# A change to a kernel

A Trainium2 kernel in Tile. Each change is traced through the code before it is run; then its result is given, and at the end why.

## The inputs

From the reference program:

~~~python
D_MODEL = 2048
BATCH = 1
SEQ = 512
DEPTH = 1
HEAD_DIM = 128
FOX_HEADS = 8
RET_HEADS = 8
FOX_WIDTH = FOX_HEADS * HEAD_DIM
RET_WIDTH = RET_HEADS * HEAD_DIM
N_BRANCH = 2
Q_BLOCK = 128
RET_CHUNK = 128
N_GROUPS = 4
EXPERTS_PER_GROUP = 8
N_EXPERTS = N_GROUPS * EXPERTS_PER_GROUP
TOP_K = 2
D_EXPERT = 512
EXPERT_BLOCK = 128
ROPE_BASE = 10000.0
EPS = 1e-6
IN_WIDTH = 3 * FOX_WIDTH + FOX_HEADS + 4 * RET_WIDTH + N_BRANCH * D_MODEL
kernel_name = 'fox_retnet_hier_moe_block'
_drawn_inputs = setup_inputs
def setup_inputs(seed: int = 0) -> dict:
    key = jax.random.key(seed)
    ks = jax.random.split(key, 20)
    f32 = jnp.float32
    nrm = lambda k, shape, scale: jax.random.normal(k, shape, f32) * scale
    x = jax.random.normal(ks[0], (BATCH, SEQ, D_MODEL), f32)
    offsets = jax.random.randint(ks[1], (BATCH, 1), 0, 1024, dtype=jnp.int32)
    positions = offsets + jnp.arange(SEQ, dtype=jnp.int32)[None, :]
    return {
        'x': x,
        'positions': positions,
        'norm_mix_w': 1.0 + nrm(ks[2], (DEPTH, D_MODEL), 0.02),
        'w_in': nrm(ks[3], (DEPTH, D_MODEL, IN_WIDTH), D_MODEL ** -0.5),
        'fox_b_f': 2.0 + nrm(ks[4], (DEPTH, FOX_HEADS), 0.1),
        'ret_gn_w': 1.0 + nrm(ks[5], (DEPTH, RET_WIDTH), 0.02),
        'w_branch': nrm(ks[6], (DEPTH, N_BRANCH, FOX_WIDTH, D_MODEL), FOX_WIDTH ** -0.5),
        'b_gate': nrm(ks[7], (DEPTH, N_BRANCH, D_MODEL), 0.01),
        'w_out': nrm(ks[8], (DEPTH, D_MODEL, D_MODEL), D_MODEL ** -0.5),
        'norm_ffn_w': 1.0 + nrm(ks[9], (DEPTH, D_MODEL), 0.02),
        'w_router_group': nrm(ks[10], (DEPTH, D_MODEL, N_GROUPS), D_MODEL ** -0.5),
        'b_router_group': nrm(ks[11], (DEPTH, N_GROUPS), 0.01),
        'w_router_expert': nrm(ks[12], (DEPTH, D_MODEL, N_EXPERTS), D_MODEL ** -0.5),
        'b_router_expert': nrm(ks[13], (DEPTH, N_EXPERTS), 0.01),
        'w1': nrm(ks[14], (DEPTH, N_EXPERTS, D_MODEL, D_EXPERT), D_MODEL ** -0.5),
        'w3': nrm(ks[15], (DEPTH, N_EXPERTS, D_MODEL, D_EXPERT), D_MODEL ** -0.5),
        'w2': nrm(ks[16], (DEPTH, N_EXPERTS, D_EXPERT, D_MODEL), D_EXPERT ** -0.5),
        'norm_final_w': 1.0 + nrm(ks[17], (D_MODEL,), 0.02),
    }
def setup_inputs(seed=0):
    import zlib
    import numpy as np
    out = dict(_drawn_inputs(seed))
    spreads = {}
    factors = {'ret_gn_w': 4.189,
     'b_gate': 8.0,
     'b_router_group': 22.255,
     'b_router_expert': 4.861,
     'norm_final_w': 7.997,
     'fox_b_f': 3.283,
     'norm_ffn_w': 3.441}
    for name, (base, spread) in spreads.items():
        noise = np.random.default_rng([zlib.crc32(name.encode()), seed]).standard_normal(out[name].shape)
        drawn = base * np.exp(spread * noise) if base else spread * noise
        out[name] = jnp.asarray(drawn.astype(out[name].dtype))
    for name, factor in factors.items():
        out[name] = (out[name] * factor).astype(out[name].dtype)
    return out
~~~

## The kernel

This version passes the check below. Parts that the changes do not touch are left out, as marked.

~~~python
import itertools
import math
from contextlib import ExitStack
import concourse.bass as bass
import concourse.tile as tile
from concourse import mybir
from concourse.bass import ds, IndirectOffsetOnAxis
from concourse.masks import make_identity
from concourse._compat import with_exitstack
F32 = mybir.dt.float32
F32R = mybir.dt.float32r
BF = mybir.dt.bfloat16
I32 = mybir.dt.int32
AF = mybir.ActivationFunctionType
OP = mybir.AluOpType
AX = mybir.AxisListType
PSUM = bass.MemoryType.PSUM
DRAM = bass.MemoryType.DRAM
P = 128
D = 2048
T = 512
NT = T // P
KT = D // P
H = 8
NG = 4
EPG = 8
NE = 32
DE = 512
SLOTS = 64
MAXBLK = 15
EPS = 1e-6
NEG = -1e30
ROPE_BASE = 10000.0
def units_a():
    u = []
    for q in range(2):
        u += [("fv", q, g) for g in range(4)]
# ... lines 38 to 49 left out
class Stream:
    def __init__(self, tc, raw, split):
        self.tc, self.nc, self.raw, self.split = tc, tc.nc, raw, split
        self.src, self.cur, self.half = None, None, 2
    def first(self, src):
        self.cur, self.half = self.raw.tile([P, 2, 2048], F32, name="wraw"), 0
        self.src = src
    def unit(self, src_of=None, after=None, whole=False):
        nc = self.nc
        if self.half == 2:
            self.cur, self.half = self.raw.tile([P, 2, 2048], F32, name="wraw"), 0
            nc.sync.dma_start(self.cur, src_of())
        w = self.cur[:, self.half, :]
        if whole:
            self.half += 1
            return w, None
        hl = self.split.tile([P, 2, 2048], F32R, name="whl")
        hi, lo = hl[:, 0], hl[:, 1]
        n = 2048
        if after is not None:
            with self.tc.issue_after(after[0]), self.tc.issue_after(after[1]):
                nc.scalar.copy(hi, w)
                nc.vector.tensor_sub(lo, w, hi.bitcast(F32))
            self.half += 1
            return hi, lo
        if self.src is not None:
            n = 512 if self.half == 0 else 2048
        for q in range(2048 // n):
            c = slice(q * n, (q + 1) * n)
            if self.src is not None:
                nc.sync.dma_start(w[:, c], self.src[:, self.half, c])
                if n < 2048:
                    self.fill(q)
            nc.scalar.copy(hi[:, c], w[:, c])
            nc.vector.tensor_sub(lo[:, c], w[:, c], hi[:, c].bitcast(F32))
        self.half += 1
        if self.half == 2:
            self.src = None
        return hi, lo
def bcast_rows(src, off, n):
    return bass.AP(tensor=src.tensor, offset=src.offset + off, ap=[[0, P], [1, n]])
def rsqrt(nc, pool, v, n):
    t = pool.tile([P, n], F32, name="rs_t")
    w = pool.tile([P, n], F32, name="rs_w")
# ... lines 94 to 96 left out
    for _ in range(3):
        if n == 1:
            nc.vector.scalar_tensor_tensor(t, w, v, w, op0=OP.mult, op1=OP.mult)
        else:
            nc.vector.tensor_mul(t, w, w)
            nc.vector.tensor_mul(t, t, v)
# ... lines 103 to 106 left out
def hybrid_block(ctx, tc, a, out):
    nc = tc.nc
    order = units_a()
    pool = lambda name, bufs=1, **k: tc.tile_pool(name=name, bufs=bufs, **k)
    hold = lambda name, bufs=1, **k: ctx.enter_context(pool(name, bufs, **k))
    def b3(ap, *shape):
        return ap.to_broadcast([P] + list(shape))
    ctx.enter_context(tc.manual_schedule(engines={mybir.EngineType.SP}))
    consts = hold("consts")
    small = hold("small", 3)
    dram = hold("dram", 1, space=DRAM)
    raw = hold("raw", 2)
    split = hold("split", 2)
    stream = Stream(tc, raw, split)
    pos = [0]
    def unit(kind, i, g=0, after=None):
        assert order[pos[0]] == (kind, i, g), (order[pos[0]], kind, i, g)
        k = pos[0]
        pos[0] += 1
        if k == 0:
            stream.first(a["wA"][0].rearrange("p (u n) -> p u n", u=2))
        return stream.unit(lambda: a["wA"][k // 2].rearrange("p (u n) -> p u n", u=2), after)
    nmw = consts.tile([P, KT], F32, name="nmw")
    nc.sync.dma_start(nmw, a["norm_mix_w"])
    ident = consts.tile([P, P], F32, name="ident")
    make_identity(nc, ident)
    nfw = consts.tile([P, KT], F32, name="nfw")
    nc.gpsimd.dma_start(nfw, a["norm_ffn_w"])
    NR = NG + NE
    gates_d = [[dram.tile([P, T], F32, name=f"gate{n}_{j}") for j in range(KT)] for n in range(2)]
    c_d = dram.tile([H, T], F32, name="c_d")
    ybuf = dram.tile([2 * T, D], F32, name="ybuf")
    scL = ExitStack()
    xin = scL.enter_context(pool("xload", 3, side="right"))
    scO = ExitStack()
    vp = scO.enter_context(pool("v", 8, reuse_waits="tile"))
    scX = ExitStack()
    xp = scX.enter_context(pool("xn", 1))
    xh = xp.tile([P, KT, T], F32R, name="xh")
    xl = xp.tile([P, KT, T], F32R, name="xl")
# ... lines 147 to 150 left out
    scT = ExitStack()
    ca = scT.enter_context(pool("ca", 1, reuse_waits="tile"))
    at = scT.enter_context(pool("at", 2, reuse_waits="tile"))
    def work(name, shape=(P, T), dtype=F32):
        return at.tile(list(shape), dtype, name=name, tag="work", bufs=6)
    rcol = ca.tile([P, NT], F32, name="rcol")
    rrow = ca.tile([P, T], F32, name="rrow")
    xts = {}
    def load_x(g, part=None):
        if g not in xts:
            xts[g] = xin.tile([P, 4, T], F32, name="xt")
        xt = xts[g]
        parts = range(4) if part is None else (part,)
        nc.sync.dma_start(xt[:, parts[0]:parts[-1] + 1], a["xT"][:, 4 * g + parts[0]:4 * g + parts[-1] + 1])
        for kk in parts:
            k = 4 * g + kk
            nc.scalar.activation(xh[:, k], xt[:, kk], AF.Copy, scale=nmw[:, k:k + 1])
            nc.vector.scalar_tensor_tensor(xl[:, k], xt[:, kk], nmw[:, k:k + 1], xh[:, k].bitcast(F32),
                                           op0=OP.mult, op1=OP.subtract)
    stream.fill = lambda q: load_x(0, q)
    def inv_rms():
        ss = small.tile([P, NT], F32, name="ss4")
        for t in range(NT):
            xt = xin.tile([P, D], F32, name="xt")
            nc.sync.dma_start(xt, a["x"][t * P:(t + 1) * P])
            nc.scalar.activation(xt, xt, AF.Square, accum_out=ss[:, t:t + 1])
        nc.vector.tensor_scalar(ss, ss, 1.0 / D, EPS, op0=OP.mult, op1=OP.add)
        nc.vector.tensor_copy(rcol, rsqrt(nc, small, ss, NT))
        rr = psT.tile([P, NT, P], F32, name="pt")
        for t in range(NT):
            nc.tensor.matmul(rr[:, t], rcol[:, t:t + 1].to_broadcast([P, P]), ident, start=True, stop=True)
        nc.scalar.copy(rrow, rr.rearrange("p a b -> p (a b)"))
    def proj_T(kind, i):
        hi, lo = unit(kind, i)
        acc = pj.tile([P, T], F32, name="acc")
        for k in range(KT):
            wh, wl = hi[:, k * P:(k + 1) * P], lo[:, k * P:(k + 1) * P]
            nc.tensor.matmul(acc, wh, xh[:, k], start=(k == 0), stop=False)
            nc.tensor.matmul(acc, wh, xl[:, k], start=False, stop=False)
            nc.tensor.matmul(acc, wl, xh[:, k], start=False, stop=(k == KT - 1))
        return acc
    def proj_V(kind, q):
        v = [vp.tile([P, T], F32, name="v") for _ in range(NT)]
        accs = [pj.tile([P, T], F32, name="acc") for _ in range(NT)]
# ... lines 195 to 212 left out
    cq = ca.tile([P, NT, H], F32, name="cq")
    def decay():
        wf = xin.tile([P, KT, H], F32, name="wf", bufs=1)
        nc.gpsimd.dma_start(wf, a["w_f"])
        wfs = xin.tile([P, KT, 40], F32R, name="wfs", bufs=1)
# ... lines 218 to 222 left out
        acc = pj.tile([P, T], F32, name="acc")
# ... lines 224 to 226 left out
        bf = ca.tile([H, 1], F32, name="bf")
# ... lines 228 to 243 left out
        pt = psT.tile([P, 4, P], F32, name="pt")
# ... lines 245 to 247 left out
    zero = at.tile([P, P], F32, name="zero", bufs=1)
    nc.gpsimd.memset(zero, 0.0)
    def fox_head(h, v):
        acc = proj_T("fq", h)
        qT = at.tile([P, T], F32, name="qT")
        nc.vector.scalar_tensor_tensor(qT, acc, 1.0 / math.sqrt(P), rrow, op0=OP.mult, op1=OP.mult)
        acc = proj_T("fk", h)
        kT = at.tile([P, T], F32, name="kT")
        nc.vector.tensor_mul(kT, acc, rrow)
        ck = at.tile([P, T], F32, name="ck", bufs=1)
        nc.gpsimd.dma_start(ck, bcast_rows(c_d, h * T, T))
        po = psT.tile([P, 4, P], F32, name="pt")
        hs = slice((h % 4) * P, (h % 4 + 1) * P)
        for t in range(NT):
            n = (t + 1) * P
            ts_ = slice(t * P, n)
            S = psS.tile([P, T], F32, name="S")
# ... lines 265 to 270 left out
            mx = small.tile([P, 1], F32, name="mx")
            nc.vector.reduce_max(mx, s[:, :n], axis=AX.X)
            nm = small.tile([P, 1], F32, name="nm")
            nc.vector.tensor_scalar_mul(nm, mx, -1.0)
            sm = small.tile([P, 1], F32, name="sm")
            nc.scalar.activation(s[:, :n], s[:, :n], AF.Exp, bias=nm, accum_out=sm)
            rs = small.tile([P, 1], F32, name="rs")
            nc.vector.reciprocal(rs, sm)
            nc.vector.tensor_scalar_mul(s[:, :n], s[:, :n], rs)
            pp = psS.tile([P, T], F32, name="S")
# ... lines 281 to 291 left out
    def rope_tables():
        cst = ca.tile([P, 2], F32, name="cst")
# ... lines 294 to 297 left out
        kk = work("kk")
        cos = ca.tile([P, T], F32, name="cos")
        sin = ca.tile([P, T], F32, name="sin")
# ... lines 301 to 303 left out
        nc.vector.tensor_scalar(kk, kk, 12582912.0, None, op0=OP.subtract)
# ... lines 305 to 316 left out
    def rotate(acc, cos, sin, name):
        sw = work("sw")
        nc.scalar.copy(sw[0:64], acc[64:128])
        nc.scalar.copy(sw[64:128], acc[0:64])
        r = at.tile([P, T], F32, name=name)
        nc.vector.tensor_mul(r, acc, cos)
        nc.gpsimd.tensor_mul(sw, sw, sin)
        nc.vector.tensor_add(r, r, sw)
        return r
    def ret_head(h, v, cos, sin, gnw):
        qr = rotate(proj_T("rq", h), cos, sin, "qT")
        kr = rotate(proj_T("rk", h), cos, sin, "kT")
        acc = proj_T("rg", h)
# ... lines 330 to 334 left out
        dec = at.tile([P, T], F32, name="ck", bufs=1)
        nc.gpsimd.dma_start(dec, a["decay"][h])
        W = []
        for j in range(NT):
            n = T - j * P
            S = psS.tile([P, T], F32, name="S")
# ... lines 341 to 344 left out
        po = psT.tile([P, 4, P], F32, name="pt")
# ... lines 346 to 350 left out
        st = small.tile([P, NT, 6], F32, name="st")
        mv = small.tile([P, NT, 2], F32, name="mv")
# ... lines 353 to 355 left out
        ve = small.tile([P, NT], F32, name="ve")
        nc.vector.tensor_scalar(ve, mv[:, :, 1], EPS, None, op0=OP.add)
        r = rsqrt(nc, small, ve, NT)
        on = work("on", (P, NT, P))
# ... lines 360 to 362 left out
        pp = psS.tile([P, T], F32, name="S")
# ... lines 364 to 368 left out
    scA = ExitStack()
    o_pool = scA.enter_context(pool("oT", 1, side="right", reuse_waits="tile"))
    oT = [o_pool.tile([P, T], F32, name=f"oT{i}") for i in range(2 * H)]
    for q in range(2):
# ... lines 373 to 377 left out
    gnw = ca.tile([P, H], F32, name="gnw")
# ... lines 379 to 383 left out
    bg = ca.tile([P, 2, KT], F32, name="bg")
# ... lines 385 to 393 left out
    def split_o(pl, tag, i):
        oh.append(pl.tile([P, T], F32R, name=f"oh{i}", tag=tag))
        ol.append(pl.tile([P, T], F32R, name=f"ol{i}", tag=tag))
        hi = nc.scalar.copy(oh[i], oT[i])
        lo = nc.vector.tensor_sub(ol[i], oT[i], oh[i].bitcast(F32))
        return lo.ins, hi.ins
# ... lines 400 to 402 left out
    scX.close()
    os_pool = scO.enter_context(pool("os", 2 * (2 * H - NT), reuse_waits="tile"))
    done = []
    for i in range(NT, 2 * H):
        done.append(split_o(os_pool, "os", i))
    scA.close()
    scM = ExitStack()
    mp = scM.enter_context(pool("mT", 1, side="right", reuse_waits="tile"))
    mh = [mp.tile([P, T], F32R, name=f"mh{j}") for j in range(KT)]
    ml = [mp.tile([P, T], F32R, name=f"ml{j}") for j in range(KT)]
    with pool("mtmp", 2, reuse_waits="tile") as mt:
        for j in range(KT):
            hi, lo = unit("br", j, after=done[3] if j == 1 else None)
            gs, bs = [], []
            for n in range(2):
                g = mt.tile([P, T], F32, name=f"g{n}")
                nc.gpsimd.dma_start(g, gates_d[n][j])
                gs.append(g)
                b = pj.tile([P, T], F32, name="acc")
# ... lines 422 to 433 left out
    scO.close()
    hp = hold("h3", 1, reuse_waits="tile")
    h3 = [hp.tile([P, NT, D], BF, name=f"h3_{i}") for i in range(3)]
    rp = [hold("route", 1, reuse_waits="tile")]
    ones = rp[0].tile([P, P], BF, name="ones")
    nc.gpsimd.memset(ones, 1.0)
    upper = rp[0].tile([P, P], BF, name="upper")
    nc.gpsimd.affine_select(upper, ones, pattern=[[1, P]], compare_op=OP.is_gt, fill=0.0, base=0,
                            channel_multiplier=-1)
    slot1 = rp[0].tile([P, 2, SLOTS], F32, name="slot1")
    nc.gpsimd.iota(slot1, pattern=[[0, 2], [1, SLOTS]], base=1, channel_multiplier=0,
                   allow_small_or_imprecise_dtypes=True)
    rev = rp[0].tile([P, EPG], F32, name="rev")
    nc.gpsimd.iota(rev, pattern=[[-1, EPG]], base=EPG, channel_multiplier=0,
                   allow_small_or_imprecise_dtypes=True)
    br = rp[0].tile([P, NR], F32, name="br")
    nc.gpsimd.dma_start(br, bcast_rows(a["b_router"], 0, NR))
    tok2 = rp[0].tile([P, NT], F32, name="tok2")
    nc.gpsimd.iota(tok2, pattern=[[2 * P, NT]], base=0, channel_multiplier=0,
                   allow_small_or_imprecise_dtypes=True)
    par2 = rp[0].tile([P, NT], F32, name="par2")
    nc.gpsimd.iota(par2, pattern=[[0, NT]], base=0, channel_multiplier=2,
                   allow_small_or_imprecise_dtypes=True)
    aux = rp[0].tile([P, NT, 40], BF, name="aux")
    nc.gpsimd.memset(aux[:, :, 5:8], -4096.0)
    nc.gpsimd.tensor_copy(aux[:, :, 3], tok2)
    nc.gpsimd.tensor_copy(aux[:, :, 4], par2)
    ssh = rp[0].tile([P, NT, 4], F32, name="ssh")
    sum100 = rp[0].tile([P, NR], F32, name="sum100")
    nc.vector.tensor_add(sum100, ident[:, :NR], ident[:, 64:64 + NR])
    def f(name, *shape):
        return rp[0].tile([P] + list(shape), F32, name=name)
    with pool("wr", 1, reuse_waits="tile") as wrp, pool("ht", 2, reuse_waits="tile") as ht:
        wr = wrp.tile([P, KT, NR], F32, name="wr")
        nc.gpsimd.dma_start(wr, a["w_router"])
        nc.vector.tensor_mul(wr, wr, b3(nfw[:, :, None], KT, NR))
        wrs = wrp.tile([P, KT, 100], F32R, name="wrs")
        zr = ht.tile([P, KT, 28], F32, name="zr", tag="l1", bufs=1)
# ... lines 472 to 475 left out
        lg = [psT.tile([P, 2 * P], F32, name=f"lg{p}", tag="pt") for p in range(2)]
        lgs = ht.tile([P, T], F32, name="l1", bufs=1)
        for c in range(4):
            cs = slice(c * T, (c + 1) * T)
            accs = [pj.tile([P, T], F32, name="acc") for _ in range(NT)]
            hc = ht.tile([P, NT, T], F32, name="hc", bufs=1)
            nc.gpsimd.dma_start(hc, a["x"].rearrange("(t p) d -> p t d", p=P)[:, :, cs])
            def residual(t):
                nc.vector.tensor_add(hc[:, t], accs[t], hc[:, t])
            def squares(t):
                sq = ht.tile([P, T], BF, name="sq", bufs=1)
                nc.scalar.activation(sq, hc[:, t], AF.Square, accum_out=ssh[:, t, c:c + 1])
            def turned(blocks):
                pt = psS.tile([P, T], F32, name="S")
                for n, (k, t) in enumerate(blocks):
                    nc.tensor.transpose(pt[:, n * P:(n + 1) * P], hc[:, t, k * P:(k + 1) * P], ident)
                hh = ht.tile([P, T], F32R, name="hh")
                hl = ht.tile([P, T], F32R, name="hl")
                nc.scalar.copy(hh, pt)
                nc.vector.tensor_sub(hl, pt, hh.bitcast(F32))
                return hh, hl
            def logits(d, p, hh, hl):
                nc.tensor.matmul(lg[p][:100], wrs[:, d], hh, start=(d == 0), stop=False)
                nc.tensor.matmul(lg[p][:100], wrs[:, d], hl, start=False, stop=(d == KT - 1))
            def halves(a, i):
                return (x[:, 2 * i * P:(2 * i + 2) * P] for x in a)
            def pair_logits(p, parts):
                for n, hhl in enumerate(parts):
                    for i in range(2):
                        logits(4 * c + 2 * n + i, p, *halves(hhl, i))
                i = nc.scalar.copy(lgs[:100, 2 * p * P:(2 * p + 2) * P], lg[p][:100])
                for t in (2 * p, 2 * p + 1):
                    nc.tensor.matmul(pv[:, t], lgs[:100, t * P:(t + 1) * P], sum100[:100], start=True, stop=True)
                return i
            def pair(p):
                return [turned([(k, t) for k in (2 * n, 2 * n + 1) for t in (2 * p, 2 * p + 1)])
                        for n in range(2)]
            def split_h(t):
                nc.scalar.copy(h3[0][:, t, cs], hc[:, t])
                nc.gpsimd.tensor_sub(hc[:, t], hc[:, t], h3[0][:, t, cs])
                nc.scalar.copy(h3[1][:, t, cs], hc[:, t])
                nc.gpsimd.tensor_sub(h3[2][:, t, cs], hc[:, t], h3[1][:, t, cs])
            last = c == 3
            for g in range(4):
                hi, lo = unit("wo", c, g)
                for t in range(NT):
                    if last and g == 3 and t == 3:
                        residual(0), residual(1)
                        p01 = pair(0)
                    for kk in range(4):
                        k = 4 * g + kk
                        s = slice(t * P, (t + 1) * P)
                        wh, wl = hi[:, kk * T:(kk + 1) * T], lo[:, kk * T:(kk + 1) * T]
                        nc.tensor.matmul(accs[t], mh[k][:, s], wh, start=(k == 0), stop=False)
                        nc.tensor.matmul(accs[t], mh[k][:, s], wl, start=False, stop=False)
                        nc.tensor.matmul(accs[t], ml[k][:, s], wh, start=False, stop=(k == KT - 1))
            if last:
                residual(2), residual(3)
                p23 = pair(1)
                pv = psS.tile([P, NT, NR], F32, name="pv", tag="S")
                pair_logits(0, p01)
                logits_out = pair_logits(1, p23)
                for t in range(NT):
                    squares(t)
            else:
                for t in range(NT):
                    residual(t)
# ... lines 543 to 551 left out
        nc.vector.tensor_scalar(vh, vh, 1.0 / D, EPS, op0=OP.mult, op1=OP.add)
        rh = rsqrt(nc, rp[0], vh, NT)
        nc.vector.tensor_mul(L, pv, b3(rh[:, :, None], NT, NR))
        nc.vector.tensor_add(L, L, b3(br[:, None, :], NT, NR))
    scM.close()
    scP.close()
    scC = ExitStack()
    rp[0] = scC.enter_context(pool("route2", 1, reuse_waits="tile"))
    idb = rp[0].tile([P, P], BF, name="idb")
    nc.gpsimd.tensor_copy(idb, ident)
    fold = rp[0].tile([P, P], F32, name="fold")
    half = P // 2
    nc.vector.tensor_add(fold[:, :half], ident[:, :half], ident[:, half:])
    nc.vector.tensor_add(fold[:, half:], ident[:, :half], ident[:, half:])
    iota32 = rp[0].tile([P, NE], F32, name="iota32")
    nc.gpsimd.iota(iota32, pattern=[[1, NE]], base=0, channel_multiplier=0,
                   allow_small_or_imprecise_dtypes=True)
    def first_max(src, *n):
        def spread(x):
            return x.unsqueeze(len(n)).to_broadcast([P] + list(n))
        x = f"fm{len(tags)}"
        tags.append(x)
# ... lines 574 to 579 left out
        nc.vector.tensor_tensor(s, src, spread(m), op=OP.is_equal)
        nc.vector.tensor_mul(s, s, rv.to_broadcast([P] + list(n)))
        nc.vector.reduce_max(m2, s, axis=AX.X)
        nc.vector.tensor_tensor(oh, s, spread(m2), op=OP.is_equal)
        return m, oh
    tags, scr = [], {}
    LE = L[:, :, NG:].rearrange("p t (g j) -> p t g j", g=NG)
# ... lines 587 to 592 left out
    A = rp[0].tile([P, NT, NE], BF, name="A")
# ... lines 594 to 597 left out
    nc.vector.tensor_add(A, A1.rearrange("p t g j -> p t (g j)"), A2)
    psA = scC.enter_context(pool("psA", 2, space=PSUM))
    psG = scC.enter_context(pool("psG", 2, space=PSUM))
    psR = scC.enter_context(pool("psR", 2, space=PSUM))
    psY = scC.enter_context(pool("psY", 2, space=PSUM))
    rk = psY.tile([P, NT, NE], F32, name="rk", tag="y")
    for t in range(NT):
        for u in range(t):
            nc.tensor.matmul(rk[:, t], ones, A[:, u], start=(u == 0), stop=False)
        nc.tensor.matmul(rk[:, t], upper, A[:, t], start=(t == 0), stop=True)
    rank1 = f("rank1", NT, NE)
    nc.vector.scalar_tensor_tensor(rank1, rk, 1.0, A, op0=OP.add, op1=OP.mult)
    def split3(dst, src):
        r = f("s3", NT)
        nc.vector.tensor_copy(dst[:, :, 0], src)
        nc.vector.tensor_sub(r, src, dst[:, :, 0])
        nc.vector.tensor_copy(dst[:, :, 1], r)
        nc.vector.tensor_sub(dst[:, :, 2], r, dst[:, :, 1])
    split3(aux, rh)
    fwk = rp[0].tile([KT, P], F32, name="fwk")
    nc.gpsimd.dma_start(fwk, a["norm_final_w"].rearrange("o (k p) -> (o k) p", p=P))
    auxw = rp[0].tile([P, NT, 3], BF, name="auxw")
    cp = scC.enter_context(pool("cx", 2, reuse_waits="tile"))
    raw2 = scC.enter_context(pool("raw2", 2, reuse_waits="tile"))
    gathering = []
    def prep(rsel, is2, eng, late=False):
        S = cp.tile([P, NT, P], BF, name="S")
        for t in range(NT):
            i = eng.tensor_scalar(S[:, t], slot1.rearrange("p a b -> p (a b)"), rsel[:, t:t + 1], None,
                                  op0=OP.is_equal)
        gathering.append(i.ins)
        ax = psY.tile([P, 40], F32, name="ax", tag="y")
        for t in range(NT):
            nc.tensor.matmul(ax, S[:, t], aux[:, t], start=(t == 0), stop=(t == NT - 1))
        rs = cp.tile([P, 1], F32, name="rs", bufs=3)
        nc.vector.reduce_sum(rs, ax[:, 0:3], axis=AX.X)
        xs = cp.tile([P, KT, SLOTS], F32, name="xs")
        for g in range(2):
            ks = slice(8 * g, 8 * g + 8)
            gp = psG.tile([P, 8, SLOTS], F32, name="gp")
            for d in range(8):
                for t in range(NT):
                    for i in range(3):
                        nc.tensor.matmul(gp[:, d], h3[i][:, t, (8 * g + d) * P:(8 * g + d + 1) * P],
                                         S[:, t, :SLOTS], start=(t == 0 and i == 0),
                                         stop=(t == NT - 1 and i == 2))
            nc.vector.tensor_mul(xs[:, ks], gp, b3(nfw[:, ks, None], 8, SLOTS))
        if late:
            ws = psY.tile([P, 3], F32, name="ws", tag="y")
            for t in range(NT):
                nc.tensor.matmul(ws, S[:, t], auxw[:, t], start=(t == 0), stop=(t == NT - 1))
            wsl = cp.tile([P, 1], F32, name="wsl", bufs=1)
            nc.vector.reduce_sum(wsl, ws, axis=AX.X)
            sp = psR.tile([P, NT, P], F32, name="tr")
            for t in range(NT):
                nc.tensor.matmul(sp[:, t], S[:, t], idb, start=True, stop=True)
            sT = cp.tile([P, NT, P], F32R, name="sT", bufs=1)
            nc.scalar.copy(sT, sp)
            return xs, rs, (wsl, sT)
        ix = cp.tile([P, 1], F32, name="ix", bufs=3)
        idx = cp.tile([P, 1], I32, name="idx", bufs=3)
        nc.vector.reduce_sum(ix, ax[:, 3:6], axis=AX.X)
        nc.vector.scalar_tensor_tensor(idx, ix, 4096.0, is2(ax[:, 8:40]), op0=OP.add, op1=OP.add)
        return xs, rs, idx
    def halves_mm(acc, st, w, first, last):
        for m in range(2):
            nc.tensor.matmul(acc[m * SLOTS:(m + 1) * SLOTS], st, w[m], start=first, stop=last)
    def gemm1(blk, pieces):
        xs, rs, idx = blk
        acc = psA.tile([P, DE], F32, name="ab")
        for g in range(4):
            w = next(pieces)
            for kk in range(4):
                k = 4 * g + kk
                halves_mm(acc, xs[:, k], [w[:, m, kk * DE:(kk + 1) * DE] for m in range(2)],
                          k == 0, k == KT - 1)
        sb = cp.tile([P, DE], F32, name="ab", bufs=1)
        nc.scalar.activation(sb, acc, AF.Copy, scale=rs)
        tr = psR.tile([P, 4, P], F32, name="tr")
        for k in range(4):
            nc.tensor.transpose(tr[:, k], sb[:, k * P:(k + 1) * P], ident)
        sg = cp.tile([P, 4, SLOTS], F32, name="sg", bufs=1)
        nc.scalar.activation(sg, tr[:, :, :SLOTS], AF.Silu)
        gs = cp.tile([P, 4, SLOTS], F32, name="gs")
        last_ins.append(nc.vector.tensor_mul(gs, tr[:, :, SLOTS:], sg))
        return gs, idx
    last_ins = []
    yp = []
    def gemm2(blk, pieces, late=False):
        gs, idx = blk
        if late:
            wsl, sT = idx
            ys = yp[0].tile([P, D], F32R, name="ys")
        else:
            ysb = yp[0].tile([SLOTS, D], F32, name="ysb")
        for q in range(2):
            w = next(pieces)
            y = psY.tile([P, DE], F32, name="y")
            for k in range(4):
                halves_mm(y, gs[:, k], [w[:, m, k * DE:(k + 1) * DE] for m in range(2)], k == 0, k == 3)
            for m in range(2):
                ym = y[m * SLOTS:(m + 1) * SLOTS]
                cs = slice((2 * q + m) * DE, (2 * q + m + 1) * DE)
                if late:
                    yt = cp.tile([SLOTS, DE], F32, name="yt")
                    nc.scalar.activation(yt, ym, AF.Copy, scale=wsl[m * SLOTS:(m + 1) * SLOTS])
                    nc.scalar.copy(ys[:SLOTS, cs], yt)
                    nc.vector.tensor_sub(ys[SLOTS:, cs], yt, ys[:SLOTS, cs].bitcast(F32))
                elif m:
                    nc.vector.tensor_copy(ysb[:, cs], ym)
                else:
                    nc.scalar.copy(ysb[:, cs], ym)
        if late:
            return sT, ys
        nc.gpsimd.indirect_dma_start(
            out=ybuf, out_offset=IndirectOffsetOnAxis(ap=idx[:SLOTS, :1], axis=0),
            in_=ysb, in_offset=None, bounds_check=2 * T - 1, oob_is_err=False)
    loads = iter(itertools.cycle([raw, raw, split, split, raw2, raw2]))
    def piece_tile(pl):
        return pl.tile([P, 2, 2048], F32, name="wraw", tag="whl" if pl is split else "wraw")
    def w13(we, g):
        return we.rearrange("(m q) p (u n) -> m q u p n", m=3, u=2)[:2, g // 2, g % 2].rearrange("m p n -> p m n")
    def w2(we, q):
        return we[4 + q].rearrange("p (u n) -> p u n", u=2)
    def pieces_of(e, part):
        for i in range(2 if part else 4):
            w = piece_tile(next(loads))
            nc.sync.dma_start(w, (w2 if part else w13)(a["wM"][e], i))
            yield w
    def prep_e(e):
        return prep(rank1[:, :, e], lambda c: c[:, e:e + 1], nc.gpsimd if e else nc.vector, e == NE - 1)
    def extra_blocks():
        cnt = psY.tile([P, NE], F32, name="cnt", tag="y")
        for t in range(NT):
            nc.tensor.matmul(cnt, ones, A[:, t], start=(t == 0), stop=(t == NT - 1))
        nb, gt, en = f("nb", NE), f("gt", NE), f("en", NE)
        nc.vector.tensor_scalar(nb, cnt, float(SLOTS), None, op0=OP.is_gt)
        for i in range(2, T // SLOTS):
            nc.vector.tensor_scalar(gt, cnt, float(i * SLOTS), None, op0=OP.is_gt)
            nc.vector.tensor_add(nb, nb, gt)
        nc.vector.memset(gt, 1.0)
        nc.vector.tensor_tensor_scan(en, gt, nb, 0.0, op0=OP.mult, op1=OP.add)
        sta, it = f("sta", NE), f("it", 1)
        nc.vector.tensor_sub(sta, en, nb)
        nc.vector.memset(it, 0.0)
        nblk = rp[0].tile([P, 1], I32, name="nblk")
        nc.vector.tensor_copy(nblk, en[:, NE - 1:NE])
        eid = rp[0].tile([P, 1], I32, name="eid")
        return nblk, eid, sta, en, it
    def spread_fw():
        fw = yp[0].tile([P, D], F32, name="fw")
        for g in range(4):
            b = psR.tile([P, 4, P], F32, name="tr")
            for k in range(4):
                j = 4 * g + k
                nc.tensor.matmul(b[:, k], ident[:KT, j:j + 1].to_broadcast([KT, P]), fwk, start=True, stop=True)
            nc.scalar.copy(fw[:, g * T:(g + 1) * T], b.rearrange("p a b -> p (a b)"))
        return fw
    def mixing():
        def softmax_parts(src, m, n, name):
            s, z = f(name + "x", NT, n), f(name + "z", NT)
            nc.vector.tensor_sub(s, src, b3(m[:, :, None], NT, n))
            nc.scalar.activation(s, s, AF.Exp)
            nc.vector.reduce_sum(z, s, axis=AX.X)
            nc.vector.reciprocal(z, z)
            return s, z
        _, pg = softmax_parts(L[:, :, :NG], gm, NG, "pg")
        sel, es, m1 = LE2, f("es", NT, EPG), f("m1", NT)
        nc.vector.tensor_mul(sel, LE, ohg_b)
        nc.vector.reduce_sum(es, sel.rearrange("p t g j -> p t j g"), axis=AX.X)
        nc.vector.reduce_max(m1, es, axis=AX.X)
        pe, pz = softmax_parts(es, m1, EPG, "pe")
        nc.vector.tensor_mul(pe, pe, b3(pz[:, :, None], NT, EPG))
        wt, wsum = f("wt", 2, NT), f("wsum", NT)
        for n, one in enumerate((A1, A2.rearrange("p t (g j) -> p t g j", g=NG))):
            nc.vector.tensor_mul(sel, one, b3(pe[:, :, None, :], NT, NG, EPG))
            nc.vector.reduce_sum(wt[:, n], sel, axis=AX.XY)
        nc.vector.tensor_add(wsum, wt[:, 0], wt[:, 1])
        nc.vector.reciprocal(wsum, wsum)
        nc.vector.tensor_mul(wsum, wsum, pg)
        for n in range(2):
            nc.vector.tensor_mul(wt[:, n], wt[:, n], wsum)
        wl, w2 = f("wl", NT), f("wl2", NT)
        nc.vector.tensor_mul(wl, wt[:, 0], A1.rearrange("p t g j -> p t (g j)")[:, :, NE - 1])
        nc.vector.tensor_mul(w2, wt[:, 1], A2[:, :, NE - 1])
        nc.vector.tensor_add(wl, wl, w2)
        split3(auxw, wl)
        return wt
    yp.append(scC.enter_context(pool("yout", 1, reuse_waits="tile")))
    x0 = prep_e(0)
    prev = None
    for e in range(NE):
        if e == NE - 1:
            gemm2(prev, pieces_of(e - 1, 1))
            fw = spread_fw()
        cur = gemm1(x0, pieces_of(e, 0))
        if e == 8:
            with tc.issue_after(last_ins[-1].ins):
                nblk, eid, sta, en, it = extra_blocks()
        if e == 12:
            with tc.issue_after(last_ins[-1].ins):
                wtf = mixing()
        if e + 1 < NE:
            x0 = prep_e(e + 1)
        if 0 < e < NE - 1:
            gemm2(prev, pieces_of(e - 1, 1))
        prev = cur
    def diagonals():
        dgs = cp.tile([P, NT, P], F32, name="dgs", tag="ab", bufs=1)
        for t in range(NT):
            nc.gpsimd.tensor_scalar_mul(dgs[:, t], ident, wtf[:, 1, t:t + 1])
        return dgs
    dgs = diagonals()
    sT, ys = gemm2(prev, pieces_of(NE - 1, 1), True)
    yv = ybuf.rearrange("(t p k) d -> t p k d", p=P, k=2)
    def combine(dgs, first=False):
        def load_y(t):
            yb = piece_tile(next(loads) if first else raw)
            nc.sync.dma_start(yb, yv[t])
            return [[yb[:, k, c * T:(c + 1) * T] for c in range(4)] for k in range(2)]
        ybs = [load_y(t) for t in range(NT)] if first else None
        for t in range(NT):
            y0, y1 = ybs[t] if first else load_y(t)
            r = raw2.tile([P, D], F32, name="res", tag="wraw")
            dg = dgs[:, t]
            ss = small.tile([P, 4], F32, name="ss4")
            for c in (2, 3, 0, 1):
                cs = slice(c * T, (c + 1) * T)
                pr = psY.tile([P, T], F32, name="y") if c % 2 else psA.tile([P, T], F32, name="ab")
                for i in range(3):
                    nc.tensor.matmul(pr, idb, h3[i][:, t, cs], start=(i == 0), stop=False)
                if c:
                    nc.tensor.matmul(pr, dg, y1[c], start=False, stop=False)
                nc.tensor.matmul(pr, sT[:, t], ys[:, cs], start=False, stop=True)
                nc.vector.scalar_tensor_tensor(r[:, cs], y0[c], wtf[:, 0, t:t + 1], pr,
                                               op0=OP.mult, op1=OP.add)
                if not c:
                    nc.vector.scalar_tensor_tensor(r[:, cs], y1[c], wtf[:, 1, t:t + 1], r[:, cs],
                                                   op0=OP.mult, op1=OP.add)
                nc.scalar.activation(pr, r[:, cs], AF.Square, accum_out=ss[:, c:c + 1])
                if c > 1:
                    nc.gpsimd.tensor_mul(r[:, cs], r[:, cs], fw[:, cs])
            v = small.tile([P, 1], F32, name="v1")
            nc.vector.reduce_sum(v, ss, axis=AX.X)
            nc.vector.tensor_scalar(v, v, 1.0 / D, EPS, op0=OP.mult, op1=OP.add)
            w = rsqrt(nc, small, v, 1)
            for c in (2, 0, 3, 1):
                cs = slice(c * T, (c + 1) * T)
                if c < 2:
                    nc.vector.scalar_tensor_tensor(r[:, cs], r[:, cs], w, fw[:, cs], op0=OP.mult, op1=OP.mult)
                else:
                    nc.scalar.activation(r[:, cs], r[:, cs], AF.Copy, scale=w)
            for c in (2, 0):
                cs = slice(c * T, (c + 2) * T)
                nc.sync.dma_start(out[t * P:(t + 1) * P, cs], r[:, cs])
    combine(dgs, True)
    n_extra = nc.values_load(nblk[0:1, 0:1], min_val=0, max_val=MAXBLK)
    with tc.If(n_extra > 0):
        with tc.For_i(0, n_extra, 1):
            ind, tmp, e1, base = f("ind", NE), f("tmp", NE), f("e1", 1), f("base", 1)
            nc.vector.tensor_scalar(ind, sta, it, None, op0=OP.is_le)
            nc.vector.tensor_scalar(tmp, en, it, None, op0=OP.is_gt)
# ... lines 860 to 865 left out
            nc.vector.tensor_sub(base, it, base)
            nc.vector.tensor_scalar(base, base, 1.0, float(SLOTS), op0=OP.add, op1=OP.mult)
            rsel, tmp4 = f("rsel", NT), f("tmp4", NT, NE)
            nc.vector.tensor_mul(tmp4, rank1, b3(ind[:, None, :], NT, NE))
            nc.vector.reduce_sum(rsel, tmp4, axis=AX.X)
            nc.vector.tensor_scalar(rsel, rsel, base, None, op0=OP.subtract)
            nc.vector.tensor_scalar_add(it, it, 1.0)
            def is2(c):
                nc.vector.tensor_mul(tmp, c, ind)
                r = cp.tile([P, 1], F32, name="is2")
                nc.vector.reduce_sum(r, tmp, axis=AX.X)
                return r
            ev = nc.values_load(eid[0:1, 0:1], engines=[mybir.EngineType.SP], min_val=0, max_val=NE - 1)
            def pieces_dyn(part):
                we = a["wM"][ds(ev, 1)].rearrange("e q p n -> (e q) p n")
                for i in range(2 if part else 4):
                    w = piece_tile(raw2)
                    nc.sync.dma_start(w, (w2 if part else w13)(we, i))
                    yield w
            gemm2(gemm1(prep(rsel, is2, nc.vector), pieces_dyn(0)), pieces_dyn(1))
        combine(diagonals())
    scC.close()
def layout(i):
    import numpy as np
    c = np.ascontiguousarray
    w = {k: np.asarray(v) for k, v in i.items()}
    win = w["w_in"][0].reshape(KT, P, -1)
    off = {"fq": 0, "fk": 1024, "fv": 2048, "rq": 3080, "rk": 4104, "rv": 5128, "rg": 6152,
           "g0": 7176, "g1": 7176 + 2048}
    wb = w["w_branch"][0].reshape(2 * H, P, D)
    wo = w["w_out"][0].reshape(KT, P, D)
    order = units_a()
    wa = np.empty((len(order) // 2, P, 2, 2048), np.float32)
    for n, (kind, j, g) in enumerate(order):
        if kind in ("fv", "rv"):
            s = win[4 * g:4 * g + 4, :, off[kind] + 512 * j:off[kind] + 512 * (j + 1)]
        elif kind == "br":
            s = wb[:, :, 128 * j:128 * (j + 1)]
        elif kind == "wo":
            s = wo[4 * g:4 * g + 4, :, 512 * j:512 * (j + 1)]
        else:
            s = win[:, :, off[kind] + 128 * j:off[kind] + 128 * (j + 1)]
        wa[n // 2, :, n % 2] = s.transpose(1, 0, 2).reshape(P, 2048)
    wm = np.empty((NE, 6, P, 2, 2048), np.float32)
    for n, k in enumerate(("w1", "w3")):
        s = w[k][0].reshape(NE, 2, 2, 4, P, DE)
        wm[:, 2 * n:2 * n + 2] = s.transpose(0, 1, 4, 2, 3, 5).reshape(NE, 2, P, 2, 2048)
    s = w["w2"][0].reshape(NE, 4, P, 2, 2, 512)
    wm[:, 4:6] = s.transpose(0, 3, 2, 4, 1, 5).reshape(NE, 2, P, 2, 2048)
    half = P // 2
    inv = ROPE_BASE ** (-np.arange(half) / half)
    rope = np.stack([np.tile(inv, 2), np.repeat([-1.0, 1.0], half)], 1).astype(np.float32)
    lg = np.log1p(-(2.0 ** (-5.0 - np.arange(H))))
    df = np.arange(T)[None, :] - np.arange(P)[:, None]
    dec = np.where(df >= 0, np.exp(np.maximum(df, 0) * lg[:, None, None]) / math.sqrt(P), 0.0)
    return {
        "x": c(w["x"][0]), "positions": c(w["positions"]), "norm_mix_w": c(w["norm_mix_w"].reshape(KT, P).T),
        "xT": c(w["x"][0].T.reshape(KT, P, T).transpose(1, 0, 2)),
        "wA": wa.reshape(-1, P, 4096), "wM": wm.reshape(NE, 6, P, 4096),
        "w_f": c(win[:, :, 3072:3080].transpose(1, 0, 2)), "fox_b_f": c(w["fox_b_f"].reshape(H, 1)),
        "ret_gn_w": c(w["ret_gn_w"].reshape(H, P).T),
        "b_gate": c(w["b_gate"].reshape(2, KT, P).transpose(2, 0, 1)),
        "norm_ffn_w": c(w["norm_ffn_w"].reshape(KT, P).T),
        "w_router": c(np.concatenate([w["w_router_group"][0], w["w_router_expert"][0]], 1)
                      .reshape(KT, P, NG + NE).transpose(1, 0, 2)),
        "b_router": c(np.concatenate([w["b_router_group"], w["b_router_expert"]], 1)),
        "norm_final_w": c(w["norm_final_w"].reshape(1, D)),
        "rope": rope, "decay": c(dec.astype(np.float32)),
    }
def kernel(**inputs):
# ... lines 936 to 938 left out
    from concourse.bass_utils import run_bass_kernel_spmd as _run
    nc = _bacc.Bacc("TRN2", target_bir_lowering=False, num_devices=1)
    arrays, args = {}, {}
    for name, v in layout(inputs).items():
        arrays[f"in_{name}_dram"] = v
        args[name] = nc.dram_tensor(f"in_{name}_dram", v.shape, _mybir.dt.from_np(v.dtype),
                                    kind="ExternalInput").ap()
    out = nc.dram_tensor("out_0_dram", (T, D), F32, kind="ExternalOutput").ap()
    with _tile.TileContext(nc, schedule_with_timeline_sim=True) as tc:
        hybrid_block(tc, args, out)
    r = _run(nc, [arrays], core_ids=[0])
    return r.results[0]["out_0_dram"].reshape(1, T, D)
~~~

## The check

Each version is built for the chip and then run in the instruction-level simulator with its race detector on. The run must end, and the outputs must be finite and agree with the reference within bounds. A version can fail by a data race, a semaphore race, a deadlock, NaN or inf, wrong values, a read of memory that it has not written, or a refusal by the build. The simulator fills memory that was never written with NaN and refuses most reads of bytes that still belong to an earlier tile. Tile gives a tile its slot at its first write; tiles of one tag take their slots in the order in which the code first writes them, while other ready work may be reordered; a deadlock over slots is found when the kernel is built. The race detector takes semaphore waits and drains, with what follows from them, as order. Queue order serves between TensorE's matmuls and transposes, except in the row-tile case below; on another engine it does not order a compute instruction's write after an earlier compute instruction's read, whatever the distance. It also counts as data races, when nothing orders them, two engines on one PSUM bank and 32-partition quadrant, reads included; two matmuls from different row tiles of one tiling mode into one bank and quadrant; and two Pool instructions in which different Q7 cores both read or both write the same 16 partitions, the cores being counted from each operand's start partition. A wait on an engine's compute instruction covers its earlier compute instructions. Most reads of SBUF or PSUM bytes last written under another tensor's name are refused, padding included.

## Change 1, to the kernel above

~~~diff
--- before.py
+++ after.py
@@ -28,6 +28,7 @@
 DE = 512
 SLOTS = 64
 MAXBLK = 15
+NR2 = 3
 EPS = 1e-6
 NEG = -1e30
 ROPE_BASE = 10000.0
@@ -559,10 +560,6 @@
     rp[0] = scC.enter_context(pool("route2", 1, reuse_waits="tile"))
     idb = rp[0].tile([P, P], BF, name="idb")
     nc.gpsimd.tensor_copy(idb, ident)
-    fold = rp[0].tile([P, P], F32, name="fold")
-    half = P // 2
-    nc.vector.tensor_add(fold[:, :half], ident[:, :half], ident[:, half:])
-    nc.vector.tensor_add(fold[:, half:], ident[:, :half], ident[:, half:])
     iota32 = rp[0].tile([P, NE], F32, name="iota32")
     nc.gpsimd.iota(iota32, pattern=[[1, NE]], base=0, channel_multiplier=0,
                    allow_small_or_imprecise_dtypes=True)
@@ -618,7 +615,12 @@
     nc.gpsimd.dma_start(fwk, a["norm_final_w"].rearrange("o (k p) -> (o k) p", p=P))
     auxw = rp[0].tile([P, NT, 3], BF, name="auxw")
     cp = scC.enter_context(pool("cx", 2, reuse_waits="tile"))
-    raw2 = scC.enter_context(pool("raw2", 2, reuse_waits="tile"))
+    raw2 = scC.enter_context(pool("raw2", 1, reuse_waits="tile"))
+    slots = [(raw, "wraw")] * 2 + [(raw2, f"r{i}") for i in range(NR2)] + [(split, "whl")] * 2
+    loads = itertools.cycle(slots)
+    def buffer(shape=(P, 4096)):
+        pl, tag = next(loads)
+        return pl.tile(list(shape), F32, name="wraw", tag=tag)
     gathering = []
     def prep(rsel, is2, eng, late=False):
         S = cp.tile([P, NT, P], BF, name="S")
@@ -665,11 +667,11 @@
     def gemm1(blk, pieces):
         xs, rs, idx = blk
         acc = psA.tile([P, DE], F32, name="ab")
-        for g in range(4):
-            w = next(pieces)
-            for kk in range(4):
-                k = 4 * g + kk
-                halves_mm(acc, xs[:, k], [w[:, m, kk * DE:(kk + 1) * DE] for m in range(2)],
+        for g in range(2):
+            w = [next(pieces), next(pieces)]
+            for kk in range(8):
+                k = 8 * g + kk
+                halves_mm(acc, xs[:, k], [w[m][:, kk * DE:(kk + 1) * DE] for m in range(2)],
                           k == 0, k == KT - 1)
         sb = cp.tile([P, DE], F32, name="ab", bufs=1)
         nc.scalar.activation(sb, acc, AF.Copy, scale=rs)
@@ -687,19 +689,20 @@
         gs, idx = blk
         if late:
             wsl, sT = idx
-            ys = yp[0].tile([P, D], F32R, name="ys")
+            ys = yp[0].tile([P, D], F32R, name="ys", tag="ysb")
         else:
             ysb = yp[0].tile([SLOTS, D], F32, name="ysb")
         for q in range(2):
             w = next(pieces)
             y = psY.tile([P, DE], F32, name="y")
             for k in range(4):
-                halves_mm(y, gs[:, k], [w[:, m, k * DE:(k + 1) * DE] for m in range(2)], k == 0, k == 3)
+                halves_mm(y, gs[:, k], [w[:, (4 * m + k) * DE:(4 * m + k + 1) * DE] for m in range(2)],
+                          k == 0, k == 3)
             for m in range(2):
                 ym = y[m * SLOTS:(m + 1) * SLOTS]
                 cs = slice((2 * q + m) * DE, (2 * q + m + 1) * DE)
                 if late:
-                    yt = cp.tile([SLOTS, DE], F32, name="yt")
+                    yt = cp.tile([SLOTS, DE], F32, name="yt", tag="xs")
                     nc.scalar.activation(yt, ym, AF.Copy, scale=wsl[m * SLOTS:(m + 1) * SLOTS])
                     nc.scalar.copy(ys[:SLOTS, cs], yt)
                     nc.vector.tensor_sub(ys[SLOTS:, cs], yt, ys[:SLOTS, cs].bitcast(F32))
@@ -712,17 +715,10 @@
         nc.gpsimd.indirect_dma_start(
             out=ybuf, out_offset=IndirectOffsetOnAxis(ap=idx[:SLOTS, :1], axis=0),
             in_=ysb, in_offset=None, bounds_check=2 * T - 1, oob_is_err=False)
-    loads = iter(itertools.cycle([raw, raw, split, split, raw2, raw2]))
-    def piece_tile(pl):
-        return pl.tile([P, 2, 2048], F32, name="wraw", tag="whl" if pl is split else "wraw")
-    def w13(we, g):
-        return we.rearrange("(m q) p (u n) -> m q u p n", m=3, u=2)[:2, g // 2, g % 2].rearrange("m p n -> p m n")
-    def w2(we, q):
-        return we[4 + q].rearrange("p (u n) -> p u n", u=2)
-    def pieces_of(e, part):
-        for i in range(2 if part else 4):
-            w = piece_tile(next(loads))
-            nc.sync.dma_start(w, (w2 if part else w13)(a["wM"][e], i))
+    def pieces_of(we, part):
+        for q in ((4, 5) if part else (0, 2, 1, 3)):
+            w = buffer()
+            nc.sync.dma_start(w, we[q])
             yield w
     def prep_e(e):
         return prep(rank1[:, :, e], lambda c: c[:, e:e + 1], nc.gpsimd if e else nc.vector, e == NE - 1)
@@ -744,15 +740,13 @@
         nc.vector.tensor_copy(nblk, en[:, NE - 1:NE])
         eid = rp[0].tile([P, 1], I32, name="eid")
         return nblk, eid, sta, en, it
-    def spread_fw():
-        fw = yp[0].tile([P, D], F32, name="fw")
+    def spread_fw(fw):
         for g in range(4):
             b = psR.tile([P, 4, P], F32, name="tr")
             for k in range(4):
                 j = 4 * g + k
                 nc.tensor.matmul(b[:, k], ident[:KT, j:j + 1].to_broadcast([KT, P]), fwk, start=True, stop=True)
             nc.scalar.copy(fw[:, g * T:(g + 1) * T], b.rearrange("p a b -> p (a b)"))
-        return fw
     def mixing():
         def softmax_parts(src, m, n, name):
             s, z = f(name + "x", NT, n), f(name + "z", NT)
@@ -788,9 +782,10 @@
     prev = None
     for e in range(NE):
         if e == NE - 1:
-            gemm2(prev, pieces_of(e - 1, 1))
-            fw = spread_fw()
-        cur = gemm1(x0, pieces_of(e, 0))
+            fw = yp[0].tile([P, D], F32, name="fw")
+            gemm2(prev, pieces_of(a["wM"][e - 1], 1))
+            spread_fw(fw)
+        cur = gemm1(x0, pieces_of(a["wM"][e], 0))
         if e == 8:
             with tc.issue_after(last_ins[-1].ins):
                 nblk, eid, sta, en, it = extra_blocks()
@@ -800,7 +795,7 @@
         if e + 1 < NE:
             x0 = prep_e(e + 1)
         if 0 < e < NE - 1:
-            gemm2(prev, pieces_of(e - 1, 1))
+            gemm2(prev, pieces_of(a["wM"][e - 1], 1))
         prev = cur
     def diagonals():
         dgs = cp.tile([P, NT, P], F32, name="dgs", tag="ab", bufs=1)
@@ -808,17 +803,16 @@
             nc.gpsimd.tensor_scalar_mul(dgs[:, t], ident, wtf[:, 1, t:t + 1])
         return dgs
     dgs = diagonals()
-    sT, ys = gemm2(prev, pieces_of(NE - 1, 1), True)
+    sT, ys = gemm2(prev, pieces_of(a["wM"][NE - 1], 1), True)
     yv = ybuf.rearrange("(t p k) d -> t p k d", p=P, k=2)
     def combine(dgs, first=False):
         def load_y(t):
-            yb = piece_tile(next(loads) if first else raw)
+            yb = buffer((P, 2, D))
             nc.sync.dma_start(yb, yv[t])
-            return [[yb[:, k, c * T:(c + 1) * T] for c in range(4)] for k in range(2)]
+            return yb[:, 0], yb[:, 1]
         ybs = [load_y(t) for t in range(NT)] if first else None
         for t in range(NT):
-            y0, y1 = ybs[t] if first else load_y(t)
-            r = raw2.tile([P, D], F32, name="res", tag="wraw")
+            r, y1 = ybs[t] if first else load_y(t)
             dg = dgs[:, t]
             ss = small.tile([P, 4], F32, name="ss4")
             for c in (2, 3, 0, 1):
@@ -827,12 +821,12 @@
                 for i in range(3):
                     nc.tensor.matmul(pr, idb, h3[i][:, t, cs], start=(i == 0), stop=False)
                 if c:
-                    nc.tensor.matmul(pr, dg, y1[c], start=False, stop=False)
+                    nc.tensor.matmul(pr, dg, y1[:, cs], start=False, stop=False)
                 nc.tensor.matmul(pr, sT[:, t], ys[:, cs], start=False, stop=True)
-                nc.vector.scalar_tensor_tensor(r[:, cs], y0[c], wtf[:, 0, t:t + 1], pr,
+                nc.vector.scalar_tensor_tensor(r[:, cs], r[:, cs], wtf[:, 0, t:t + 1], pr,
                                                op0=OP.mult, op1=OP.add)
                 if not c:
-                    nc.vector.scalar_tensor_tensor(r[:, cs], y1[c], wtf[:, 1, t:t + 1], r[:, cs],
+                    nc.vector.scalar_tensor_tensor(r[:, cs], y1[:, cs], wtf[:, 1, t:t + 1], r[:, cs],
                                                    op0=OP.mult, op1=OP.add)
                 nc.scalar.activation(pr, r[:, cs], AF.Square, accum_out=ss[:, c:c + 1])
                 if c > 1:
@@ -876,13 +870,8 @@
                 nc.vector.reduce_sum(r, tmp, axis=AX.X)
                 return r
             ev = nc.values_load(eid[0:1, 0:1], engines=[mybir.EngineType.SP], min_val=0, max_val=NE - 1)
-            def pieces_dyn(part):
-                we = a["wM"][ds(ev, 1)].rearrange("e q p n -> (e q) p n")
-                for i in range(2 if part else 4):
-                    w = piece_tile(raw2)
-                    nc.sync.dma_start(w, (w2 if part else w13)(we, i))
-                    yield w
-            gemm2(gemm1(prep(rsel, is2, nc.vector), pieces_dyn(0)), pieces_dyn(1))
+            we = a["wM"][ds(ev, 1)].rearrange("e q p n -> (e q) p n")
+            gemm2(gemm1(prep(rsel, is2, nc.vector), pieces_of(we, 0)), pieces_of(we, 1))
         combine(diagonals())
     scC.close()
 def layout(i):
~~~

### Trace

1. The diff, hunk by hunk.
 - `NR2 = 3` is a new constant.
 - `fold`, a 512-byte tile of `route2`, and its two adds go.
 - `raw2` becomes `bufs=1` with tags `r0`, `r1`, `r2`. A 7-entry `loads` cycle and `buffer()` replace `piece_tile`.
 - `gemm1` takes two pieces per half, 8 k-chunks each.
 - `gemm2`: `ys` takes tag `ysb`, the w2 slices become `(4 * m + k) * DE`, and `yt` takes tag `xs`.
 - `pieces_of` takes `we` and loads whole `we[q]`, in order 0, 2, 1, 3 or 4, 5.
 - `spread_fw` receives `fw`, which is created before the `gemm2` of expert 30.
 - `combine`: `r` is now the y0 half of the loaded tile, updated in place; the tile comes from `buffer((P, 2, D))`.
 - The extra-block loop uses `pieces_of(we, ...)` in place of `pieces_dyn`.

2. Does anything still read `fold` or `half`? No printed line after the removal does. Parts of `first_max` and a few neighbouring lines are left out, so this rests on the printed lines. `ident` has other readers and is not altered.

3. Do the w1/w3 indices match the layout? `layout` stores w1 as `s.transpose(0, 1, 4, 2, 3, 5)`, so `wM[e, 2n+a][p, (4b+c)*512+d]` holds row chunk k = 8a+4b+c. The order 0, 2, 1, 3 gives trip g=0 the pair (w1 a=0, w3 a=0) and g=1 the pair (w1 a=1, w3 a=1). First k=0 uses kk=0, middle k=8 uses g=1, kk=0, and last k=15 uses kk=7, columns 3584:4096. `start` falls at k=0 and `stop` at k=15. The arithmetic closes.

4. w2 is transposed `(0, 3, 2, 4, 1, 5)`, giving q, P, m, k, 512. Column (4m+k)*512 is what `gemm2` now reads: m=0, k=0 at 0; m=1, k=3 at 3584:4096. The output columns (2q+m)*DE are as before. Closed.

5. Do the DMA shapes fit? `we[q]` is [128, 4096] and `buffer()` gives [128, 4096], 16384 bytes per partition. For the dynamic case the rearrange `e q p n -> (e q) p n` over one expert gives [6, 128, 4096]. Shapes agree.

6. Weight slots. The cycle is raw, raw, r0, r1, r2, whl, whl: seven buffers, and `gemm1` holds two pieces at once. 32 experts use 6 each, 192 pieces; 192 mod 7 = 3, so the four preloads of the first `combine` land in r1, r2, whl, whl, four different slots. Then 196 mod 7 = 0: the loop body takes raw, raw, r0, r1, r2, whl, and its later `combine` takes whl, raw, raw, r0. Each earlier tile there has its last reader earlier in the code. No wait cycle arises over these tags.

7. Space. Growth is 16384 for `raw2`; savings are 512 (`fold`), 8192 (`ys`) and 2 × 2048 (`yt`), so the net is +3584 bytes. Large pools: raw 32768, split 32768, h3 49152, raw2 49152, yout 16384, together 180224. cx: S 2048, xs 8192, sT 2048, ab 2048, sg 1024, gs 2048 and about 400 of small tiles, near 17800. consts, small and route come to about 4400, so about 202400 before `route2`. The SBUF page of the Trainium skill gives about 208 KiB usable on trn2, 212992 bytes. Printed `route2` tiles are near 3.8 KB; the left-out ones would have to exceed about 6.5 KB to break the limit. The masks of that section are at most 512 bytes each, so a fit is likely, though the exact total cannot be formed.

8. In-place `r`. In `combine`, `r[:, cs]` is read as y0 and written over the same columns by one VectorE instruction with equal access patterns; its other tensor input `pr` is PSUM. For c = 2, 3, 0, 1 each column block is touched once before its Square. y1 is the other half of the tile. `dma_start(out..., r...)` reads last, and the tile is released after it. Legal and closed.

9. `yt` with tag `xs`, two slots. The last expert's `xs` is read by `gemm1` of e=31, which precedes the late `gemm2` in the code. Four `yt` tiles rotate, each written over [64, 512] before being read by the copy and the subtract. The loop's later `xs` tiles come after every `yt` reader. Closed.

10. `fw` is created before `gemm2(prev, ...)`, but its slot comes at its first write in `spread_fw`. Its tag has no other tile. All 2048 columns are written before `combine` reads them. Closed.

11. `ys` with tag `ysb`, in `pool("yout", 1, ...)`: one slot. Tiles of this tag in code order: `ysb` for experts 0 to 30, then `ys` in the late `gemm2`, then `ysb` again in the extra-block loop, through `gemm2(gemm1(prep(rsel, ...` with `late=False`. The first handover is sound: expert 30's scatter reads its `ysb` before `ys` is first written.

12. Can the loop's `ysb` get the slot? It needs `ys` released, so every accessor of `ys` must have finished. The first `combine` reads it in `nc.tensor.matmul(pr, sT[:, t], ys[:, cs], ...)`. After the `For_i`, inside the same `If`, `combine(diagonals())` runs that same matmul on the same `ys`; nothing rebuilds it. So the slot is freed only after instructions that follow the loop, while the loop's first copy into `ysb` waits for the slot. That is a cycle with one buffer.

13. Might the cycle be avoided at run time when `n_extra` is 0? The build traces the `If` and the loop whatever the count, and a slot deadlock is found at the build. Contrast `dgs`, which shares the one-slot tag `ab` with the loop's `sb`: it is read by the first `combine` only and made anew by `diagonals()` for the second. `sT` also lives into the second `combine`, but its tag is written only in the late path, so it does not conflict. `ys` has neither safeguard.

14. Weighing: indices, shapes, slot rotation and in-place updates hold, and space is tight but probably fits. The certain fault is the one-slot `ysb` tag: `ys` must outlive the loop whose `ysb` needs its slot. The forecast is a deadlock found at the build, with a refusal for space as the lesser alternative.

Verdict before the run: it deadlocks (chance of passing: 4 in 100).

### Result

The version deadlocked.

~~~text
DeadlockException: Deadlock detected!
Tile ysb_19286 (needed by I-18976, BassTileLoopBlock from kernel.py::850) is waiting for a slot of tag 'ysb' (without tag= or offset=, a tile's tag is its name) of pool 'yout' (bufs=1); all of that tag's slots are held by ys_18686.
If the tiles on a line above must be live at the same time, raise bufs= for their tag or give some of them another tag.
  line 936, in kernel: with _tile.TileContext(nc, schedule_with_timeline_sim=True) as tc:
~~~

## Trying a fix

Steps 11 and 12 found it: `ysb_19286`, needed by the loop block, waits for the one `ysb` slot of `yout`, held by `ys_18686` until the second `combine`. The loop's `ysb` needs another slot; the weight cycle has one free without growing SBUF.

~~~diff
--- before.py
+++ after.py
@@ -686,5 +686,5 @@
     last_ins = []
     yp = []
-    def gemm2(blk, pieces, late=False):
+    def gemm2(blk, pieces, late=False, extra=False):
         gs, idx = blk
         if late:
@@ -692,5 +692,5 @@
             ys = yp[0].tile([P, D], F32R, name="ys", tag="ysb")
         else:
-            ysb = yp[0].tile([SLOTS, D], F32, name="ysb")
+            ysb = buffer((SLOTS, D)) if extra else yp[0].tile([SLOTS, D], F32, name="ysb")
         for q in range(2):
             w = next(pieces)
@@ -872,5 +872,5 @@
             ev = nc.values_load(eid[0:1, 0:1], engines=[mybir.EngineType.SP], min_val=0, max_val=NE - 1)
             we = a["wM"][ds(ev, 1)].rearrange("e q p n -> (e q) p n")
-            gemm2(gemm1(prep(rsel, is2, nc.vector), pieces_of(we, 0)), pieces_of(we, 1))
+            gemm2(gemm1(prep(rsel, is2, nc.vector), pieces_of(we, 0)), pieces_of(we, 1), extra=True)
         combine(diagonals())
     scC.close()
~~~

The loop takes raw, raw, r0, r1 for `gemm1`, r2 for `ysb` and both whl slots for w2: seven distinct slots, so nothing waits on `ys`. The second `combine` takes raw, raw, r0, r1, whose readers are earlier. The result needs 8192 of 16384 bytes, so space is unchanged. Whether the change's own total fits SBUF remains the main risk, since some tiles are left out, but a fit is likely. Chance of passing: 80 in 100.

The patched version passed the check.

The run confirms that the deadlock is gone and that the pools fit. No printed line shows whether `n_extra` was above 0 in that run, so it does not show that the loop body itself was executed. It says nothing of a chip, where the patched version was not run. The patch cures the fault and keeps every hunk of the change. It gives up the spare weight slot of the loop body, which now takes all seven. A tag of its own for `ys` is no other place to mend: it costs 8192 bytes more, and with that step 7's own figures pass about 208 KiB.

## Why change 1 failed

The deciding rule comes from code and message: a slot is held until the tile's last accessor, and a one-slot tag cannot hold a tile that must still be read after a later tile of that tag is first written. In the kernel before the change, `ys` had its own tag and hence its own slot, so no `ysb` ever waited for it.

On a chip. The build stops while the instructions are being ordered, so no program exists and nothing reaches a chip.

The trace in hindsight. The forecast was right, by the right cause. Steps 11 to 13 decided it.

Step 8 is false where it says "each column block is touched once before its Square". For c = 0, `if not c:` writes `r` a second time from `y1` before the Square, and that instruction's tensor inputs are both SBUF halves of one tile. The update stays in place over equal columns, so the version is no worse for it.

Recounted and sound: 192 mod 7 = 3, 196 mod 7 = 0, net growth 16384 − 512 − 8192 − 4096 = 3584 bytes, large pools 180224.

Step 7 rested partly on left-out `route2` tiles, step 2 on printed readers only. The patched version passed with the same pools and all the change's other edits, which settles space, the removal of `fold` and `half`, and the path that the simulated run took. The values that the loop computes are settled only if that run entered the loop.

To carry over. When a change puts a long-lived tile under the tag of a one-slot pool, list every later tile of that tag, including those inside a runtime loop, and check that no access of the long-lived tile has to come after the first write of any of them. A runtime loop is scheduled as one block, so a reader that has to follow the loop also follows every write inside it.
